# A change to a kernel

A Trainium2 kernel in raw Bass. Each change is traced through the code before it is run; then its result is given, and at the end why.

## The inputs

From the reference program:

~~~python
D_MODEL = 1024
BATCH = 1
SEQ = 512
DEPTH = 2
CHUNK = 64
N_MIXERS = 4
Q_BLOCK = 128
EPS = 1e-6
SUBLN_EPS = 1e-5
NEG = -1e30
N_BUCKETS = 32
MAX_DISTANCE = 128
N_ATT_HEADS = 8
DA_HEADS = N_ATT_HEADS
DA_DIM = D_MODEL // (2 * DA_HEADS)
DA_VDIM = 2 * DA_DIM
CONV_WIDTH = 31
SA_HEADS = N_ATT_HEADS
SA_DIM = D_MODEL // SA_HEADS
SA_LATENT = 256
IDX_HEADS = 8
IDX_DIM = 64
TOPK_MAX = 256
SA_QBLOCK = 64
SA_IN = D_MODEL + SA_LATENT + IDX_HEADS * IDX_DIM + IDX_DIM + IDX_HEADS
SG_CHUNK = 128
SG_WIDTH = 2 * D_MODEL
SG_GROUPS = 8
FFN_DIM = 2816
FFN_CONV = 3
kernel_name = "hybrid_streaming_interleaved_trunk"
~~~

The reference program's inputs, by name, type and shape:

~~~text
x: float32 [1, 512, 1024]
c: float32 [1, 1024]
rel_table: float32 [32, 8]
ada_w: float32 [2, 1024, 6144]
ada_b: float32 [2, 6144]
norm_g: float32 [2, 2, 1024]
final_g: float32 [1024]
da_w_in: float32 [1, 1024, 3072]
da_lam: float32 [1, 4, 64]
da_subln_g: float32 [1, 128]
da_w_out: float32 [1, 1024, 1024]
cv_w_pw1: float32 [1, 1024, 2048]
cv_b_pw1: float32 [1, 2048]
cv_w_dw: float32 [1, 31, 1024]
cv_b_dw: float32 [1, 1024]
cv_ln_g: float32 [1, 1024]
cv_ln_b: float32 [1, 1024]
cv_w_pw2: float32 [1, 1024, 1024]
cv_b_pw2: float32 [1, 1024]
sa_w_in: float32 [0, 1024, 1864]
sa_kv_g: float32 [0, 256]
sa_w_uk: float32 [0, 256, 8, 128]
sa_w_uv: float32 [0, 256, 8, 128]
sa_w_out: float32 [0, 1024, 1024]
sg_w_in: float32 [0, 1024, 4096]
sg_b_in: float32 [0, 4096]
sg_ln_g: float32 [0, 2048]
sg_ln_b: float32 [0, 2048]
sg_w_s: float32 [0, 8, 128, 128]
sg_b_s: float32 [0, 8, 128]
sg_w_out: float32 [0, 2048, 1024]
sg_b_out: float32 [0, 1024]
ff_w_up: float32 [2, 1024, 5632]
ff_w_dw: float32 [2, 3, 5632]
ff_b_dw: float32 [2, 5632]
ff_w_down: float32 [2, 2816, 1024]
~~~

## The kernel

This version passes the check below. Parts that the changes do not touch are left out, as marked.

~~~python
from contextlib import ExitStack
from math import exp
import numpy as np
import concourse.bass as bass
from concourse import mybir
F32 = mybir.dt.float32
F32R = mybir.dt.float32r
ALU = mybir.AluOpType
ACT = mybir.ActivationFunctionType
P = 128
D = 1024
S = 512
DK = D // P
HEADS = 8
HD = D // (2 * HEADS)
QT = S // P
CHUNK = 64
FF = 2816
FM = FF // P
TAPS = 31
N_BUCKETS = 32
EPS = 1e-6
# ... lines 23 to 33 left out
for _name, _n in (("c", DK), ("ada_b", 96), ("norm_g", 32), ("final_g", DK), ("subln_g", 1),
                  ("b_pw1", 16), ("b_dw", 8), ("ln_g", 8), ("ln_b", 8), ("b_pw2", 8),
                  ("w_dw", 8 * TAPS), ("ff", 2 * FM * 8)):
    PARAMS[_name] = PARAM_COLS
    PARAM_COLS += _n
class Phase:
    def __init__(self, group, tile, per_group, groups):
        self.group, self.tile, self.per_group, self.groups = group, tile, per_group, groups
        self.bodies = groups // 2
# ... lines 43 to 47 left out
OUT = HEAD.after(2, DK // 2)
UP0 = OUT.after(2, FM)
DOWN0 = UP0.after(3, DK)
PW1 = DOWN0.after(2, DK)
PW2 = PW1.after(2, DK // 2)
UP1 = PW2.after(2, FM)
DOWN1 = UP1.after(3, DK)
# ... lines 55 to 67 stand in the diff
    def body(self, i):
        self.i, self.n = i, 0
    def loop(self, step):
        self.start, self.n, self.step = self.start + self.n, 0, step
    def tick(self):
        self.n += 1
        return 1
    def now(self, back=0):
        v = self.start + self.n - back
        return v + self.i * self.step if self.step else v
    def end_loop(self, bodies):
        assert self.n == self.step, (self.n, self.step)
        self.start += bodies * self.step
        self.step, self.i, self.n = 0, 0, 0
def trunk(nc, w_tiles, ada_w, params, x_in, consts, table, lam, scratch, out):
    with ExitStack() as ctx:
# ... lines 84 to 87 left out
        def sb(name, shape, dtype=F32):
            t = at(name, shape, dtype, cursor[0])
            offset_of[name] = cursor[0]
            cursor[0] += (4 * int(np.prod(shape[1:])) + 63) // 64 * 64
            return t
        def sem(name):
            return ctx.enter_context(nc.semaphore(name))
# ... lines 95 to 101 left out
        ident = sb("ident", [P, P])
        ones = sb("ones", [P, P])
# ... lines 104 to 130 left out
        bias = sb("bias", [P, HEADS, S])
# ... lines 132 to 155 left out
        ada_late = at("ada_late", [P, 4, 2, S], F32, h_base)
        acc_late = at("acc_late", [P, S], F32, h_base + 4 * 2 * S * 4)
        cursor[0] = big
        u_pad = sb("u_pad", [P, 2, TAPS - 1 + S])
        y = sb("y", [P, DK, S])
        acc_a = sb("acc_a", [P, S])
        acc_b = sb("acc_b", [P, S])
# ... lines 163 to 169 stand in the diff
        SC, PT, OB = 3, 5, 7
        params_in, consts_in = sem("params_in"), sem("consts_in")
        x_landed = [sem(f"x_landed{n}") for n in range(4)]
        raw_landed = [sem("raw_landed0"), sem("raw_landed1")]
        ada_first_landed = [sem(f"ada_first_landed{n}") for n in range(4)]
        ada_landed = [sem(f"ada_landed{n}") for n in range(2)]
        ada_mid_landed = [sem(f"ada_mid_landed{n}") for n in range(2)]
# ... lines 177 to 185 left out
        sq_ready = sem("sq_ready")
        log_ready = sem("log_ready")
        rms_ready = sem("rms_ready")
        h_hi_ready = sem("h_hi_ready")
        qk_hi, v_copied, v_hi_done = sem("qk_hi"), sem("v_copied"), sem("v_hi_done")
        exps = sem("exps")
        pt_hi_done = sem("pt_hi_done")
# ... lines 193 to 198 stand in the diff
        q_done, k_done, sc_done, pt_done = sem("q_done"), sem("k_done"), sem("sc_done"), sem("pt_done")
        o_done, ms_done, ysum_mm, dsq_mm = sem("o_done"), sem("ms_done"), sem("ysum_mm"), sem("dsq_mm")
        dve_step = sem("dve_step")
        dve_setup = sem("dve_setup")
        ada_used = sem("ada_used")
        sq_added = sem("sq_added")
        t_ready, h_ready = sem("t_ready"), sem("h_ready")
        sc_read = sem("sc_read")
        pt_read = sem("pt_read")
        qk_lo, p_ready, o_normed = sem("qk_lo"), sem("p_ready"), sem("o_normed")
# ... lines 209 to 215 stand in the diff
            return prm[:, bass.ds(n + PARAMS[name], 1)]
        def mcol(n):
            return mod[:, n:n + 1] if isinstance(n, int) else mod[:, bass.ds(n, 1)]
        def tile_of(t, n):
            return t[:, n, :] if isinstance(n, int) else t[:, bass.ds(n, 1), :].rearrange("p o s -> p (o s)")
        def f(t):
            return t.bitcast(F32)
        def lin(i, base, step):
            return base + step * i if isinstance(i, int) else i * step + base
        def piece(t, n):
            return t[n] if isinstance(n, int) else t[bass.ds(n, 1)].rearrange("o p n -> p (o n)")
        EPS5, NEG_LAM, SUB_G, EPS6, LSUM, LEXP = 0, 1, 2, 3, 4, 6
        GATE_COL = 40
        NM, SM, RS = 8, 16, 24
        def sm(n, k=1):
            return small[:, n:n + k]
# ... lines 232 to 239 left out
        def _(sp):
# ... lines 241 to 245 left out
            def load_tile(ph, i, l):
                pg = ph.per_group
                if not (isinstance(i, int) and ph.tile + 2 * pg * i + l < 2):
# ... lines 249 to 262 left out
            def load_ada(it, c, n):
                if not (isinstance(it, int) and it == 0 and c == 0 and n < 2):
# ... lines 265 to 267 left out
            with sp.Fori(0, 3) as it:
# ... lines 269 to 291 left out
            with sp.Fori(1, MID + 1) as i:
# ... lines 293 to 297 left out
            with sp.Fori(MID + 1, UP0.bodies) as i:
# ... lines 299 to 303 left out
            with sp.Fori(1, DOWN0.bodies) as i:
# ... lines 305 to 308 left out
            for l in range(4):
                load_tile(PW1, 0, l)
                load_late(DOWN0.bodies - 1, l)
            with sp.Fori(1, PW1.bodies) as i:
                for l in range(4):
                    load_tile(PW1, i, l)
            for ph in (PW2, UP1, DOWN1):
                with sp.Fori(0, ph.bodies) as i:
# ... lines 317 to 323 left out
        def _(pool):
            nc.gpsimd.memset(ones[:], 1.0).then_inc(ones_ready, 1)
            def lo_tile(ph, i, l):
# ... lines 327 to 329 left out
                nc.gpsimd.tensor_tensor(w_lo[:, slot, 0:k], w_raw[:, (ph.tile + l) % 2, 0:k],
                                        f(w_hi[:, slot, 0:k]), ALU.subtract).then_inc(lo_done, 1)
            def conv_part(i, c):
                pool.wait_ge(prod_ready, lin(i, POOL_TAPS * c + 2, 2 * POOL_TAPS))
                pool.wait_ge(y_ready, lin(i, c + 1, 2))
                b = POOL_TAPS * c
                nc.gpsimd.tensor_tensor(acc_p[:], prod[:, b % 3], prod[:, (b + 1) % 3],
                                        ALU.add).then_inc(pool_conv, 2)
                for n in range(2, POOL_TAPS):
                    pool.wait_ge(prod_ready, lin(i, b + n + 1, 2 * POOL_TAPS))
                    pool.wait_ge(pool_conv, lin(i, b + n, 2 * POOL_TAPS))
                    nc.gpsimd.tensor_tensor(acc_p[:], acc_p[:], prod[:, (b + n) % 3],
                                            ALU.add).then_inc(pool_conv, 1)
            def bias_copy(g, par):
                nc.gpsimd.tensor_copy(tmps[par][:], tile_of(bias, g)).then_inc(bias_ready, 1)
# ... lines 345 to 347 left out
            for h in range(HEADS):
                nc.gpsimd.tensor_tensor(bias[:, h, S - P:S], bias[:, h, S - P:S], mask, ALU.add)\
# ... lines 350 to 354 left out
            with pool.Fori(0, 3) as it:
# ... lines 356 to 360 left out
            for ph in (OUT, UP0, DOWN0):
                with pool.Fori(0, ph.bodies) as i:
                    for l in range(2 * ph.per_group):
                        lo_tile(ph, i, l)
            for l in range(4):
                lo_tile(PW1, 0, l)
            with pool.Fori(0, PW1.bodies - 1) as i:
# ... lines 368 to 371 left out
            for c in range(2):
                for l in (2 * c, 2 * c + 1):
                    lo_tile(PW2, 0, l)
                conv_part(PW1.bodies - 1, c)
            for l in range(4):
                lo_tile(PW2, 1, l)
            for ph in (UP1, DOWN1):
                with pool.Fori(0, ph.bodies) as i:
# ... lines 380 to 382 left out
        def _(act):
            act.dma_start(tab[:], table).then_inc(consts_in, 16)
            act.dma_start(ident[:], consts[:, RELS_PAD + 2 * P:RELS_PAD + 3 * P]).then_inc(consts_in, 16)
# ... lines 386 to 388 left out
            def split_tile(ph, i, l):
# ... lines 390 to 393 left out
                nc.scalar.activation(w_hi[:, slot, 0:k], w_raw[:, t % 2, 0:k], ACT.Copy).then_inc(hi_done, 1)
# ... lines 395 to 401 left out
            nc.scalar.activation(rel_rows[:, 0:S], psum[0:HEADS, PT, :], ACT.Copy).then_inc(pt_read, 1)
            act.wait_ge(pt_done, 2)
            nc.scalar.activation(rel_rows[:, S:RELS_PAD], psum[0:HEADS, PT + 1, 0:RELS_PAD - S], ACT.Copy)\
              .then_inc(pt_read, 1)
            act.wait_ge(pt_read, 2)
            act.dma_start(scratch, rel_rows[:]).then_inc(rel_out, 16)
            def inverse_rms(n):
                if n:
                    act.wait_ge(sum_mm, n)
                else:
# ... lines 412 to 418 stand in the diff
                if m >= 2:
                    act.wait_ge(sq_added, m - 1)
                nc.scalar.activation(tmps[m % 2][:], x[:, m], ACT.Square).then_inc(sq_ready, 1)
            inverse_rms(0)
            def hi_of_h(n, m):
                act.wait_ge(t_ready, 8 * n + m + 1)
                nc.scalar.activation(h_hi[:, m], turns[m % 3], ACT.Identity,
                                     bias=mod[:, SHIFT[n] + m:SHIFT[n] + m + 1]).then_inc(h_hi_ready, 1)
# ... lines 427 to 431 left out
            nc.scalar.activation(sm(LEXP, 2), sm(LSUM, 2), ACT.Exp).then_inc(ms_read, 1)
            act.wait_ge(rel_out, 16)
            act.dma_start(bias[:], bass.AP(scratch.tensor, 0, [[1, P], [RELS_PAD, HEADS], [1, S]])).then_inc(rel_back, 16)
# ... lines 435 to 445 left out
            def qk_hi_of(it, c, par):
                act.wait_ge(q_done, lin(it, c + 1, 2))
                nc.scalar.activation(q_hi[:, par], psum[:, 0], ACT.Copy, scale=HD ** -0.5).then_inc(qk_hi, 1)
                act.wait_ge(k_done, lin(it, c + 1, 2))
                nc.scalar.activation(k_hi[:, par], psum[:, 1], ACT.Copy).then_inc(qk_hi, 1)
            qk_hi_of(0, 0, 0)
            for h in range(HEADS):
                act.wait_ge(pt_done, 3 + h)
                nc.scalar.activation(bias[:, h], psum[:, PT + h % 2], ACT.Copy).then_inc(pt_read, 1)
                if h == 1:
                    split_tile(HEAD, 0, 5)
            def attend_act(it, c, splits, next_qk):
                def exp_of(i, mp):
                    act.wait_ge(sc_read, lin(it, SC0 + 8 * c + 2 * i + mp + 1, 16))
                    nc.scalar.activation(z_of(i, mp), z_of(i, mp), ACT.Exp, bias=sm(NM + 2 * i + mp), scale=-1.0,
                                         accum_out=sm(SM + 2 * i + mp)).then_inc(exps, 1)
                def pt_hi_of(i):
                    act.wait_ge(pt_done, lin(it, PT0 + 5 * c + 2 + i, 10))
                    nc.scalar.activation(pt_hi[:, 0:i + 1, P * i:P * (i + 1)],
                                         psum[:, PT + (i + 1) % 2, 0:P * (i + 1)].rearrange("p (j q) -> p j q", q=P),
                                         ACT.Copy).then_inc(pt_hi_done, 1)
                splits = list(splits)
                act.wait_ge(used, lin(it, c + 1, 2))
                nc.scalar.activation(v_t[:], psum[:, 2], ACT.Copy).then_inc(v_copied, 1)
# ... lines 470 to 472 left out
                nc.scalar.activation(v_hi[:].rearrange("p j d -> p (j d)"), psum[:, PT], ACT.Copy).then_inc(v_hi_done, 1)
# ... lines 474 to 492 left out
                nc.scalar.activation(tile_of(o_t, lin(it, c, 2)), psum[:, OB], ACT.Copy).then_inc(o_copied, 1)
                act.wait_ge(o_normed, lin(it, c + 1, 2))
                nc.scalar.activation(o_sq[:], psum[:, OB], ACT.Square).then_inc(o_squared, 1)
                act.wait_ge(ms_done, lin(it, c + 1, 2))
                nc.scalar.activation(o_sq[:], psum[:, OB], ACT.Ln, bias=sm(EPS5), scale=1.0 / (2 * HD)).then_inc(ms_read, 1)
                act.wait_ge(ms_read, lin(it, c + 2, 2))
                nc.scalar.activation(o_sq[:], o_sq[:], ACT.Exp, scale=-0.5).then_inc(o_inv, 1)
            with act.Fori(0, 3) as it:
# ... lines 501 to 504 left out
            for m in range(DK):
                act.wait_ge(o_normed, m + 2)
                nc.scalar.activation(h_hi[:, m], o_t[:, m], ACT.Copy).then_inc(h_hi_ready, 1)
            def squares(i, c, base, per_group):
                for j in range(per_group):
# ... lines 510 to 512 left out
                    nc.scalar.activation(tmps[n % 2][:], tile_of(x, lin(i, n, 2 * per_group)),
                                         ACT.Square).then_inc(sq_ready, 1)
            def residual_phase(ph, then, base, per_group):
                if ph.bodies > 1:
                    with act.Fori(0, ph.bodies - 1) as i:
# ... lines 518 to 520 left out
                for c in range(2):
                    squares(ph.bodies - 1, c, base, per_group)
                    if then:
                        split_group(then, 0, c)
            def up_phase(ph, then, layer):
                def group(i, c, nxt):
                    act.wait_ge(used, lin(i, ph.group + c + 1, 2))
                    act.wait_ge(taps_done, lin(i, FM * layer + c + 1, 2))
                    nc.scalar.activation(pad_g[:, 2:S + 2], psum[:, 2 * c], ACT.Copy).then_inc(pad_ready, 1)
                    nc.scalar.activation(pad_v[:, 2:S + 2], psum[:, 2 * c + 1], ACT.Copy).then_inc(pad_ready, 1)
# ... lines 531 to 533 left out
                with act.Fori(0, ph.bodies - 1) as i:
                    for c in range(2):
                        group(i, c, (ph, i + 1, c))
                for c in range(2):
                    group(ph.bodies - 1, c, (then, 0, c))
            residual_phase(OUT, UP0, 0, 2)
            norm_act(1)
            up_phase(UP0, DOWN0, 0)
            residual_phase(DOWN0, PW1, DK, 1)
            norm_act(2)
            def conv_group(i, c, nxt):
                act.wait_ge(used, lin(i, PW1.group + c + 1, 2))
                if not (isinstance(i, int) and i == 0 and c == 0):
                    act.wait_ge(u_ready, lin(i, c, 2))
# ... lines 548 to 553 stand in the diff
                    if not (isinstance(i, int) and i == 0 and b < 3):
                        act.wait_ge(pool_conv, lin(i, b - 2, 2 * POOL_TAPS))
                    nc.scalar.activation(prod[:, b % 3], u_pad[:, c, n:n + S], ACT.Copy,
                                         scale=col("w_dw", lin(i, TAPS * c + n, 2 * TAPS))).then_inc(prod_ready, 1)
            for c in range(2):
                conv_group(0, c, (PW1, 1, c))
# ... lines 560 to 574 stand in the diff
                act.wait_ge(ln_silu, m + 1)
                nc.scalar.activation(h_hi[:, m], y[:, m], ACT.Copy).then_inc(h_hi_ready, 1)
            residual_phase(PW2, UP1, 2 * DK, 2)
            norm_act(3)
            up_phase(UP1, DOWN1, 1)
            residual_phase(DOWN1, None, 3 * DK, 1)
            norm_act(4)
        @block.tensor
        def _(pe):
            def mm3(dst, slot, k, rhs_hi, rhs_lo, first, last):
                nc.tensor.matmul(dst, w_hi[:, slot, k], rhs_hi, start=first, stop=False)
                nc.tensor.matmul(dst, w_hi[:, slot, k], rhs_lo, start=False, stop=False)
                return nc.tensor.matmul(dst, w_lo[:, slot, k], rhs_hi, start=False, stop=last)
            def weights_ready(ph, i, c, tiles):
                pe.wait_ge(lo_done, lin(i, ph.tile + ph.per_group * c + tiles, 2 * ph.per_group))
            def ada_product(bank, *totals):
                for j in range(4):
                    for n, total in enumerate(totals):
                        last = nc.tensor.matmul(psum[:, bank, j:j + 1], total[:, P * j:P * (j + 1)], ones[:, 0:1],
                                                start=(n == 0), stop=(n == len(totals) - 1))
                last.then_inc(ada_mm, 1)
# ... lines 596 to 599 left out
            def square_sum(n):
                pe.wait_ge(sq_added, DK * (n + 1))
                nc.tensor.matmul(psum[:, OB], ones[:], rms[:], start=True, stop=True).then_inc(sum_mm, 1)
# ... lines 603 to 607 left out
            def turn_bias(h):
# ... lines 609 to 611 left out
                nc.tensor.matmul(psum[:, PT + h % 2], flip, bias[:, h], start=True, stop=True).then_inc(pt_done, 1)
            pe.wait_ge(ones_ready, 1)
            for m in range(DK):
                pe.wait_ge(sq_ready, m + 1)
                nc.tensor.matmul(psum[:, OB], ones[:], tmps[m % 2][:], start=(m == 0),
# ... lines 617 to 619 left out
            def head_products(it, c, steps, base=0):
# ... lines 621 to 624 left out
                if not (isinstance(it, int) and it == 0 and base + c == 0):
                    pe.wait_ge(qk_lo, lin(it, 2 * (c + base), 4))
                for k in range(DK):
                    if isinstance(it, int) and it == 0 and base + c == 0:
# ... lines 629 to 635 left out
                    for step in steps.get(k, ()):
                        step()
                weights_ready(ph, i2, cc, 3)
                if not (isinstance(it, int) and it == 0 and base + c == 0):
                    pe.wait_ge(v_copied, h)
                for k in range(DK):
# ... lines 642 to 644 left out
                    for step in steps.get(DK + k, ()):
                        step()
            def attention_steps(it, c):
# ... lines 648 to 662 left out
                def turn_v():
                    pe.wait_ge(v_copied, lin(it, c + 1, 2))
                    entry_free(0)
                    for j in range(QT):
                        last = nc.tensor.transpose(psum[:, PT, P * j:P * (j + 1)], v_t[:, P * j:P * (j + 1)], ident[:])
                    last.then_inc(pt_done, 1)
                def turn_p(i):
                    pe.wait_ge(p_ready, lin(it, 4 * c + i + 1, 8))
                    entry_free(1 + i)
                    for j in range(i + 1):
                        last = nc.tensor.transpose(psum[:, PT + (i + 1) % 2, P * j:P * (j + 1)],
                                                   z_of(i, 0)[:, P * j:P * (j + 1)], ident[:])
                    last.then_inc(pt_done, 1)
                def output():
                    pe.wait_ge(pt_read, lin(it, PT0 + 6 * c + 5, 12))
                    pe.wait_ge(ms_read, lin(it, c + 1, 2))
                    for j in range(QT):
# ... lines 680 to 682 left out
                        last = nc.tensor.matmul(dst, v_lo[:, j], pt_hi[:, j, P * j:S], start=False, stop=(j == QT - 1))
                    last.then_inc(o_done, 1)
# ... lines 685 to 688 left out
                def mean_square():
                    pe.wait_ge(o_squared, lin(it, c + 1, 2))
                    nc.tensor.matmul(psum[:, OB], ones[:], o_sq[:], start=True, stop=True).then_inc(ms_done, 1)
                return {0: (turn_v, lambda: scores(0)), 1: (lambda: scores(1),), 2: (lambda: scores(2),),
                        3: (lambda: scores(3), lambda: turn_p(0)), 5: (lambda: turn_p(1),), 7: (lambda: turn_p(2),),
                        9: (lambda: turn_p(3),), 12: (output,), 13: (ada,), 15: (mean_square,)}
            beside = {DK + k: (lambda h=k: turn_bias(h),) for k in range(DK)}
            head_products(0, 0, beside)
            with pe.Fori(0, 3) as it:
                head_products(it, 0, attention_steps(it, 0), base=1)
                head_products(it, 1, attention_steps(it, 1), base=1)
            head_products(3, 0, attention_steps(3, 0), base=1)
# ... lines 701 to 713 stand in the diff
                    pair(ph, 0, c, ready)
                with pe.Fori(1, ph.bodies) as i:
                    for c in range(2):
                        pe.wait_ge(bank_sem, lin(i, bank_at + bank_step * (c - 1), 2 * bank_step))
                        pair(ph, i, c)
            def down(ph, layer):
                def group(i, c):
                    weights_ready(ph, i, c, 3)
                    n = 0
                    for j in range(3):
                        for k in range(DOWN_K[j]):
                            if isinstance(i, int) and i == 0 and c == 0:
                                pe.wait_ge(act_ready, FM * layer + n + 2)
                            last = mm3(psum[:, 2 * c], 3 * c + j, k, a_hi[:, n], a_lo[:, n], n == 0, n == FM - 1)
                            n += 1
                    last.then_inc(used, 1)
# ... lines 730 to 735 left out
            pairs(OUT, DK, x_done, 0, 2)
            square_sum(1)
            def late_ada(total, first, n):
                pe.wait_ge(ada_used, lin(n, 8 * (first + 1), 8))
                pe.wait_ge(sc_read, lin(n, LATE0 + first - MID_CH, 1))
                ada_product(4, total[:])
            def up0_pair(i, c):
                pe.wait_ge(pad_ready, lin(i, 2 * (c - 1), 4))
                pair(UP0, i, c)
            for c in range(2):
                pair(UP0, 0, c, 2 * DK)
            with pe.Fori(1, MID + 1) as i:
# ... lines 748 to 750 left out
            with pe.Fori(MID + 1, UP0.bodies) as i:
                for c in range(2):
                    up0_pair(i, c)
            group = down(DOWN0, 0)
            with pe.Fori(1, DOWN0.bodies) as i:
                for c in range(2):
                    pe.wait_ge(x_done, lin(i, DK + c - 1, 2))
                    group(i, c)
                    if c == 0:
# ... lines 760 to 774 stand in the diff
            group = down(DOWN1, 1)
            with pe.Fori(1, DOWN1.bodies) as i:
                for c in range(2):
                    pe.wait_ge(x_done, lin(i, 3 * DK + c - 1, 2))
                    group(i, c)
            square_sum(4)
        @block.vector
        def _(dve):
            own = Count()
            V = nc.vector
            V.memset(sm(EPS5), SUBLN_EPS).then_inc(dve_step, own.tick())
            V.memset(sm(EPS6), EPS).then_inc(dve_step, own.tick())
            def lambda_sums():
                dve.wait_ge(consts_in, 64)
                dve.wait_ge(params_in, 16)
                V.tensor_tensor(lam_p[:], lam_t[:, 0:4:2], lam_t[:, 1:4:2], ALU.mult).then_inc(dve_step, own.tick())
                dve.wait_ge(dve_step, own.now())
                V.reduce_sum(sm(LSUM, 2), lam_p[:], mybir.AxisListType.X).then_inc(dve_setup, 1)
                V.tensor_scalar(sm(SUB_G), col("subln_g"), 1.0 - LAMBDA_INIT, None, ALU.mult).then_inc(o_normed, 1)
            def add_squares(n, buf):
                dve.wait_ge(sq_ready, n)
                V.tensor_tensor(rms[:], rms[:], tmps[buf][:], ALU.add).then_inc(sq_added, 1)
            dve.wait_ge(dve_step, own.now())
            def ada_part(buf, k, total, first_at):
                scalar = cact[:, k:k + 1]
                if k == 0:
                    V.tensor_scalar(total, buf, scalar, None, ALU.mult).then_inc(ada_used, 1)
                else:
                    dve.wait_ge(ada_used, first_at)
                    V.scalar_tensor_tensor(out=total, in0=buf, scalar=scalar, in1=total,
                                           op0=ALU.mult, op1=ALU.add).then_inc(ada_used, 1)
            def first_chunk(ch):
                for n in range(4):
                    p = 4 * ch + n
                    dve.wait_ge(ada_first_landed[p % 4], 16 * (p // 4 + 1))
                    for kk in range(2):
# ... lines 811 to 813 left out
                        if n == 0:
                            V.tensor_scalar(total, ada_first[:, p % 4, kk], cact[:, k:k + 1], None, ALU.mult)\
                             .then_inc(ada_used, 1)
                        else:
                            dve.wait_ge(ada_used, 2 * p + kk - 1)
                            V.scalar_tensor_tensor(out=total, in0=ada_first[:, p % 4, kk], scalar=cact[:, k:k + 1],
                                                   in1=total, op0=ALU.mult, op1=ALU.add).then_inc(ada_used, 1)
            def first_out(ch):
                to = FIRST_AT[ch]
                dve.wait_ge(ada_mm, ch + 1)
                V.tensor_tensor(mod[:, to:to + 4], psum[:, SC + ch % 2, 0:4],
                                prm[:, PARAMS["ada_b"] + to:PARAMS["ada_b"] + to + 4], ALU.add).then_inc(sc_read, 1)
            def gain_of(n, lo, hi):
                s, g = SHIFT[n] + DK, PARAMS["norm_g"] + DK * n
                V.tensor_scalar(gain[:, n, lo:hi], mod[:, s + lo:s + hi], 1.0, None, ALU.add)\
                 .then_inc(dve_step, own.tick())
                dve.wait_ge(dve_step, own.now())
                V.tensor_tensor(gain[:, n, lo:hi], gain[:, n, lo:hi], prm[:, g + lo:g + hi], ALU.mult)\
                 .then_inc(dve_step, own.tick())
                dve.wait_ge(dve_step, own.now())
            def norm_tiles(n, lo, hi):
                for m in range(lo, hi + 1):
                    if m < hi:
                        if m >= 3:
                            dve.wait_ge(h_ready, HI_AT[n] + m - 2)
                        V.scalar_tensor_tensor(out=turns[m % 3], in0=x[:, m], scalar=gain[:, n, m:m + 1],
                                               in1=rms[:], op0=ALU.mult, op1=ALU.mult).then_inc(t_ready, 1)
                    if m > lo:
                        dve.wait_ge(h_hi_ready, HI_AT[n] + m)
                        V.scalar_tensor_tensor(out=h_lo[:, m - 1], in0=turns[(m - 1) % 3],
                                               scalar=mod[:, SHIFT[n] + m - 1:SHIFT[n] + m],
                                               in1=f(h_hi[:, m - 1]), op0=ALU.add, op1=ALU.subtract)\
# ... lines 846 to 864 left out
            V.tensor_tensor(sm(NEG_LAM), sm(LEXP + 1), sm(LEXP), ALU.subtract).then_inc(dve_step, own.tick())
            dve.wait_ge(dve_step, own.now())
            V.tensor_scalar(sm(NEG_LAM), sm(NEG_LAM), -LAMBDA_INIT, None, ALU.add).then_inc(dve_step, own.tick())
            def norm(n):
# ... lines 869 to 874 left out
                for m in range(DK):
                    V.scalar_tensor_tensor(out=x[:, m], in0=x[:, m], scalar=col("final_g", m),
                                           in1=rms[:], op0=ALU.mult, op1=ALU.mult).then_inc(t_ready, 1)
            def qk_lo_of(it, c, par):
                dve.wait_ge(qk_hi, lin(it, 2 * c + 1, 4))
                V.scalar_tensor_tensor(out=q_lo[:, par], in0=psum[:, 0], scalar=HD ** -0.5, in1=f(q_hi[:, par]),
                                       op0=ALU.mult, op1=ALU.subtract).then_inc(qk_lo, 1)
                dve.wait_ge(qk_hi, lin(it, 2 * c + 2, 4))
                V.tensor_tensor(k_lo[:, par], psum[:, 1], f(k_hi[:, par]), ALU.subtract).then_inc(qk_lo, 1)
            qk_lo_of(0, 0, 0)
            def attend(it, c, next_qk):
                def logits(i):
                    dve.wait_ge(sc_done, lin(it, 8 * c + 2 * i + 2, 16))
                    V.memset(sm(GATE_COL + QT * c + i), 0.0).then_inc(dve_step, own.tick())
                    for mp in range(2):
                        w = P * (i + 1)
                        V.tensor_tensor_reduce(z_of(i, mp), psum[:, SC + mp, 0:w],
                                               tmps[c][:, S - w:S], -1.0, HUGE, ALU.add, ALU.min,
                                               sm(NM + 2 * i + mp)).then_inc(sc_read, 1)
                def mix(i):
                    dve.wait_ge(exps, lin(it, 8 * c + 2 * i + 2, 16))
                    V.reciprocal(sm(RS + 2 * i, 2), sm(SM + 2 * i, 2)).then_inc(dve_step, own.tick())
                    dve.wait_ge(dve_step, own.now())
                    V.tensor_scalar(z_of(i, 1), z_of(i, 1), sm(RS + 2 * i + 1), sm(NEG_LAM), ALU.mult, ALU.mult)\
                     .then_inc(dve_step, own.tick())
                    dve.wait_ge(dve_step, own.now())
                    V.scalar_tensor_tensor(out=z_of(i, 0), in0=z_of(i, 0), scalar=sm(RS + 2 * i), in1=z_of(i, 1),
                                           op0=ALU.mult, op1=ALU.add).then_inc(p_ready, 1)
                def pt_lo_of(i):
                    dve.wait_ge(pt_hi_done, lin(it, 4 * c + i + 1, 8))
                    cols = slice(P * i, P * (i + 1))
                    V.tensor_tensor(pt_lo[:, 0:i + 1, cols],
                                    psum[:, PT + (i + 1) % 2, 0:P * (i + 1)].rearrange("p (j q) -> p j q", q=P),
                                    f(pt_hi[:, 0:i + 1, cols]), ALU.subtract).then_inc(pt_read, 1)
# ... lines 909 to 917 left out
                V.tensor_tensor(v_lo[:].rearrange("p j d -> p (j d)"), psum[:, PT],
                                f(v_hi[:].rearrange("p j d -> p (j d)")), ALU.subtract).then_inc(pt_read, 1)
# ... lines 920 to 939 left out
                ab = prm[:, b4:b4 + 4] if isinstance(it, int) else prm[:, bass.ds(b4, 4)]
                V.tensor_tensor(to, psum[:, PT + 1, 0:4], ab, ALU.add).then_inc(pt_read, 1)
                dve.wait_ge(o_inv, lin(it, c + 1, 2))
                o_g = tile_of(o_t, lin(it, c, 2))
                V.scalar_tensor_tensor(out=o_g, in0=o_g, scalar=sm(SUB_G), in1=o_sq[:],
                                       op0=ALU.mult, op1=ALU.mult).then_inc(o_normed, 1)
            own.loop(24)
            with dve.Fori(0, 3) as it:
                own.body(it)
                attend(it, 0, (it, 1, 1))
                attend(it, 1, (it + 1, 0, 0))
            own.end_loop(3)
# ... lines 952 to 956 left out
            for m in range(DK):
                dve.wait_ge(h_hi_ready, DK + m + 1)
                V.tensor_tensor(h_lo[:, m], o_t[:, m], f(h_hi[:, m]), ALU.subtract).then_inc(h_ready, 1)
            def clear_sum(n):
                dve.wait_ge(t_ready, DK * n)
                V.memset(rms[:], 0.0).then_inc(dve_step, own.tick())
                dve.wait_ge(dve_step, own.now())
# ... lines 964 to 968 left out
            def residual(i, c, ph, base, per_group, gate):
                dve.wait_ge(used, lin(i, ph.group + c + 1, 2))
                for j in range(per_group):
                    n = per_group * c + j
                    xt = tile_of(x, lin(i, n, 2 * per_group))
                    V.scalar_tensor_tensor(out=xt, in0=psum[:, 2 * c + j], scalar=mcol(lin(i, gate + n, 2 * per_group)),
                                           in1=xt, op0=ALU.mult, op1=ALU.add).then_inc(x_done, 1)
# ... lines 976 to 983 left out
            def late_out(first, n):
                dve.wait_ge(ada_mm, lin(n, first + 1, 1))
                c4 = lin(n, 4 * first, 4)
                to = mod[:, c4:c4 + 4] if isinstance(n, int) else mod[:, bass.ds(c4, 4)]
                b4 = lin(n, PARAMS["ada_b"] + 4 * first, 4)
                ab = prm[:, b4:b4 + 4] if isinstance(n, int) else prm[:, bass.ds(b4, 4)]
                V.tensor_tensor(to, psum[:, 4, 0:4], ab, ALU.add).then_inc(sc_read, 1)
            def up(layer):
                def group(i, c):
                    w = [col("ff", lin(i, 8 * (FM * layer + c) + n, 16)) for n in range(8)]
                    dve.wait_ge(pad_ready, lin(i, 2 * (FM * layer + c) + 1, 4))
                    V.tensor_scalar(tmp0[:], pad_g[:, 2:S + 2], w[2], w[3], ALU.mult, ALU.add)\
                     .then_inc(dve_step, own.tick())
                    dve.wait_ge(pad_ready, lin(i, 2 * (FM * layer + c) + 2, 4))
                    dve.wait_ge(act_ready, lin(i, FM * layer + c + 1, 2))
                    V.tensor_scalar(tmp1[:], pad_v[:, 2:S + 2], w[6], w[7], ALU.mult, ALU.add)\
                     .then_inc(dve_step, own.tick())
                    dve.wait_ge(dve_step, own.now(back=1))
                    V.scalar_tensor_tensor(out=tmp0[:], in0=pad_g[:, 1:S + 1], scalar=w[1], in1=tmp0[:],
                                           op0=ALU.mult, op1=ALU.add).then_inc(dve_step, own.tick())
                    dve.wait_ge(dve_step, own.now(back=1))
                    V.scalar_tensor_tensor(out=tmp1[:], in0=pad_v[:, 1:S + 1], scalar=w[5], in1=tmp1[:],
                                           op0=ALU.mult, op1=ALU.add).then_inc(dve_step, own.tick())
                    dve.wait_ge(dve_step, own.now(back=1))
                    V.scalar_tensor_tensor(out=tmp0[:], in0=pad_g[:, 0:S], scalar=w[0], in1=tmp0[:],
                                           op0=ALU.mult, op1=ALU.add).then_inc(conv_g, 1)
                    dve.wait_ge(dve_step, own.now())
                    V.scalar_tensor_tensor(out=tmp1[:], in0=pad_v[:, 0:S], scalar=w[4], in1=tmp1[:],
                                           op0=ALU.mult, op1=ALU.add).then_inc(taps_done, 1)
                    dve.wait_ge(silu_done, lin(i, FM * layer + c + 1, 2))
                    dve.wait_ge(taps_done, lin(i, FM * layer + c + 2, 2))
                    V.tensor_tensor(tmp1[:], tmp0[:], tmp1[:], ALU.mult).then_inc(dve_step, own.tick())
                    dve.wait_ge(dve_step, own.now())
                    m = lin(i, c, 2)
                    V.tensor_copy(tile_of(a_hi, m), tmp1[:]).then_inc(dve_step, own.tick())
                    dve.wait_ge(dve_step, own.now())
                    V.tensor_tensor(tile_of(a_lo, m), tmp1[:], f(tile_of(a_hi, m)), ALU.subtract)\
                     .then_inc(act_ready, 1)
                if layer == 0:
# ... lines 1023 to 1026 left out
                    own.loop(12)
                    with dve.Fori(1, MID) as i:
                        own.body(i - 1)
# ... lines 1030 to 1034 left out
                    own.end_loop(MID - 1)
# ... lines 1036 to 1038 left out
                first = MID + 1 if layer == 0 else 0
                own.loop(12)
                with dve.Fori(first, FM // 2) as i:
                    own.body(i - first)
                    for c in range(2):
                        group(i, c)
                own.end_loop(FM // 2 - first)
            clear_sum(1)
            for i in range(OUT.bodies):
# ... lines 1048 to 1052 left out
            def down0(i, first):
                residual(i, 0, DOWN0, DK, 1, GATE[1])
                if not first:
# ... lines 1056 to 1061 left out
            with dve.Fori(1, DOWN0.bodies) as i:
                down0(i, False)
            late_out(LATE_CH, DOWN0.bodies - 1)
            V.tensor_tensor(gated_bias[:], mod[:, GATE[2]:GATE[2] + DK],
                            prm[:, PARAMS["b_pw2"]:PARAMS["b_pw2"] + DK], ALU.mult).then_inc(dve_step, own.tick())
            norm(2)
            for m in range(DK):
# ... lines 1069 to 1075 stand in the diff
                                       in1=sig[:], op0=ALU.add, op1=ALU.mult).then_inc(u_ready, 1)
# ... lines 1077 to 1113 stand in the diff
                V.tensor_tensor(h_lo[:, m], y[:, m], f(h_hi[:, m]), ALU.subtract).then_inc(h_ready, 1)
            clear_sum(3)
            for i in range(PW2.bodies):
                for c in range(2):
                    residual(i, c, PW2, 2 * DK, 2, GATE[2])
            norm(3)
            up(1)
            clear_sum(4)
            with dve.Fori(0, DOWN1.bodies) as i:
# ... lines 1123 to 1139 left out
def kernel(**inputs):
# ... lines 1141 to 1149 left out
    def down_tiles(w):
        t = np.zeros((DK, 3, P, D), np.float32)
# ... lines 1152 to 1156 left out
        return t.reshape(3 * DK, P, D)
    pairs = lambda n: [m + n * j for m in range(n) for j in range(2)]
    w_tiles = np.concatenate([
        tiles(a["da_w_in"][0], [m + HEADS * j for m in range(HEADS) for j in range(3)]),
        tiles(a["da_w_out"][0], list(range(DK))),
        tiles(a["ff_w_up"][0], pairs(FM)), down_tiles(a["ff_w_down"][0]),
        tiles(a["cv_w_pw1"][0], pairs(DK)), tiles(a["cv_w_pw2"][0], list(range(DK))),
        tiles(a["ff_w_up"][1], pairs(FM)), down_tiles(a["ff_w_down"][1])])
# ... lines 1165 to 1168 left out
    w_dw = a["cv_w_dw"][0].reshape(TAPS, DK, P).transpose(2, 1, 0)
    params = np.concatenate([columns(a[n]) if n != "w_dw" else w_dw.reshape(P, -1) for n in (
        "c", "ada_b", "norm_g", "final_g", "da_subln_g", "cv_b_pw1", "cv_b_dw", "cv_ln_g", "cv_ln_b",
        "cv_b_pw2", "w_dw")] + [ff.reshape(P, -1)], axis=1)
# ... lines 1173 to 1184 left out
    return np.ascontiguousarray(got.transpose(2, 1, 0).reshape(1, S, D))
~~~

## The check

Each version is built for the chip and then run in the instruction-level simulator with its race detector on. The run must end, and the outputs must be finite and agree with the reference within bounds. A version can fail by a data race, a semaphore race, a deadlock, NaN or inf, wrong values, a read of memory that it has not written, or a refusal by the build. The simulator fills memory that was never written with NaN and refuses most reads of bytes that still belong to an earlier tile. The race detector takes semaphore waits and drains, with what follows from them, as order. Queue order serves between TensorE's matmuls and transposes, except in the row-tile case below; on another engine it does not order a compute instruction's write after an earlier compute instruction's read, whatever the distance. It also counts as data races, when nothing orders them, two engines on one PSUM bank and 32-partition quadrant, reads included; two matmuls from different row tiles of one tiling mode into one bank and quadrant; and two Pool instructions in which different Q7 cores both read or both write the same 16 partitions, the cores being counted from each operand's start partition. A wait on an engine's compute instruction covers its earlier compute instructions. Most reads of SBUF or PSUM bytes last written under another tensor's name are refused, padding included.

## Change 1, to the kernel above

~~~diff
--- before.py
+++ after.py
@@ -55,13 +55,16 @@
 HEAD_FROM_2 = Phase(2, 6, 3, HEADS - 2)
 PW1_FROM_2 = Phase(PW1.group + 2, PW1.tile + 4, 2, DK - 2)
 LATE0 = 4 + 8 * HEADS
+SQ_ORDER = (4, 5, 0, 1, 2, 3, 6, 7)
 FIRST_AT = (0, DK, DK // 2, DK + DK // 2)
 MID = 8
 MID_CH, LATE_CH = 12, 12 + MID
 SHIFT = (0, 24, 48, 72)
 GATE = (16, 40, 64, 88)
 HI_AT = (0, 2 * DK, 3 * DK, 5 * DK)
-POOL_TAPS = 9
+POOL_TAPS, PE_TAPS = 9, 4
+DVE_FROM = POOL_TAPS + PE_TAPS
+SHIFT_TILES = 3
 class Count:
     def __init__(self):
         self.start, self.step, self.i, self.n = 0, 0, 0, 0
@@ -163,7 +166,10 @@
         acc_p = sb("acc_p", [P, S])
         prod = sb("prod", [P, 3, S])
         sig = sb("sig", [P, S])
-        mean = sb("mean", [P, S])
+        diag = sb("diag", [P, 2, PE_TAPS, P])
+        shift = sb("shift", [P, S])
+        delta = sb("delta", [P, S])
+        rstd = sb("rstd", [P, S])
         dev_sq = sb("dev_sq", [P, 2, S])
         assert cursor[0] <= end
         psum = ctx.enter_context(nc.psum_tensor("psum", [P, 8, S], F32))
@@ -193,6 +199,7 @@
         o_copied, o_squared, ms_read, o_inv = sem("o_copied"), sem("o_squared"), sem("ms_read"), sem("o_inv")
         pad_ready, silu_done = sem("pad_ready"), sem("silu_done")
         sig_ready, prod_ready = sem("sig_ready"), sem("prod_ready")
+        diag_ready = sem("diag_ready")
         devsq_ready, ln_rstd, ln_silu = sem("devsq_ready"), sem("ln_rstd"), sem("ln_silu")
         used = sem("used")
         sum_mm, ada_mm = sem("sum_mm"), sem("ada_mm")
@@ -209,7 +216,8 @@
         x_done = sem("x_done")
         conv_g, taps_done, act_ready = sem("conv_g"), sem("taps_done"), sem("act_ready")
         u_ready, y_ready = sem("u_ready"), sem("y_ready")
-        dev_ready, ln_inv, ln_t = sem("dev_ready"), sem("ln_inv"), sem("ln_t")
+        taps_mm = sem("taps_mm")
+        shift_ready, dev_ready, var_ready, ln_t = sem("shift_ready"), sem("dev_ready"), sem("var_ready"), sem("ln_t")
         def col(name, n=0):
             if isinstance(n, int):
                 return prm[:, PARAMS[name] + n:PARAMS[name] + n + 1]
@@ -412,7 +420,7 @@
                     act.wait_ge(sq_added, DK)
                     act.wait_ge(dve_step, 2)
                 nc.scalar.activation(rms[:], psum[:, OB], ACT.Ln, bias=sm(EPS6), scale=1.0 / D).then_inc(log_ready, 1)
-                act.wait_ge(log_ready, n + 1)
+                act.wait_ge(log_ready, n + 1 if n < 3 else n + 2)
                 nc.scalar.activation(rms[:], rms[:], ACT.Exp, scale=-0.5).then_inc(rms_ready, 1)
             for m in range(DK):
                 act.wait_ge(x_landed[m // 2], 16)
@@ -548,6 +556,12 @@
                 nc.scalar.activation(sig[:], psum[:, 2 * c + 1], ACT.Sigmoid,
                                      bias=col("b_pw1", lin(i, DK + c, 2))).then_inc(sig_ready, 1)
                 split_group(*nxt)
+                if not (isinstance(i, int) and i == 0):
+                    act.wait_ge(taps_mm, lin(i, c - 1, 2))
+                for n in range(PE_TAPS):
+                    nc.scalar.activation(diag[:, c, n], ident[:], ACT.Copy,
+                                         scale=col("w_dw", lin(i, TAPS * c + POOL_TAPS + n, 2 * TAPS)))\
+                      .then_inc(diag_ready, 1)
                 act.wait_ge(u_ready, lin(i, c + 1, 2))
                 for n in range(POOL_TAPS):
                     b = POOL_TAPS * c + n
@@ -560,15 +574,24 @@
             with act.Fori(1, PW1.bodies - 1) as i:
                 for c in range(2):
                     conv_group(i, c, (PW1, i + 1, c))
+            def dev_square(n):
+                m = SQ_ORDER[n]
+                if m >= DK // 2:
+                    act.wait_ge(y_ready, m + 2)
+                else:
+                    act.wait_ge(dev_ready, m + 1)
+                if n >= 2:
+                    act.wait_ge(dsq_mm, n - 1)
+                nc.scalar.activation(dev_sq[:, n % 2], y[:, m], ACT.Square).then_inc(devsq_ready, 1)
             for c in range(2):
+                dev_square(c)
                 conv_group(PW1.bodies - 1, c, (PW2, 0, c))
-            for m in range(DK):
-                act.wait_ge(dev_ready, m + 1)
-                if m >= 2:
-                    act.wait_ge(dsq_mm, m - 1)
-                nc.scalar.activation(dev_sq[:, m % 2], y[:, m], ACT.Square).then_inc(devsq_ready, 1)
-            act.wait_ge(ln_inv, 1)
-            nc.scalar.activation(mean[:], mean[:], ACT.Sqrt).then_inc(ln_rstd, 1)
+            for n in range(2, DK):
+                dev_square(n)
+            act.wait_ge(var_ready, 1)
+            nc.scalar.activation(rstd[:], rstd[:], ACT.Ln, bias=sm(EPS6)).then_inc(log_ready, 1)
+            act.wait_ge(log_ready, 4)
+            nc.scalar.activation(rstd[:], rstd[:], ACT.Exp, scale=-0.5).then_inc(ln_rstd, 1)
             for m in range(DK):
                 act.wait_ge(ln_t, m + 1)
                 nc.scalar.activation(y[:, m], y[:, m], ACT.Silu, bias=col("ln_b", m)).then_inc(ln_silu, 1)
@@ -701,13 +724,16 @@
             for _, steps in sorted(attention_steps(3, 1).items()):
                 for step in steps:
                     step()
-            def pair(ph, i, c, ready=None):
+            def pair(ph, i, c, ready=None, beside=()):
                 weights_ready(ph, i, c, 2)
                 for k in range(DK):
                     if ready is not None:
                         pe.wait_ge(h_ready, ready + k + 1)
                     for j in range(2):
                         last = mm3(psum[:, 2 * c + j], 3 * c + j, k, h_hi[:, k], h_lo[:, k], k == 0, k == DK - 1)
+                    if k == DK // 2 - 1:
+                        for step in beside:
+                            step()
                 last.then_inc(used, 1)
             def pairs(ph, ready, bank_sem, bank_at, bank_step):
                 for c in range(2):
@@ -760,15 +786,46 @@
                         late_ada(acc_late, LATE_CH, i - 1)
             late_ada(acc_late, LATE_CH, DOWN0.bodies - 1)
             square_sum(2)
-            pairs(PW1, 3 * DK, u_ready, 0, 1)
-            for m in range(DK):
+            def pe_taps(t):
+                pe.wait_ge(diag_ready, PE_TAPS * (t + 1))
+                pe.wait_ge(u_ready, t + 1)
+                if t >= 2:
+                    pe.wait_ge(y_ready, t)
+                for n in range(PE_TAPS):
+                    tap = POOL_TAPS + n
+                    last = nc.tensor.matmul(psum[:, 6 + t % 2], diag[:, t % 2, n], u_pad[:, t % 2, tap:tap + S],
+                                            start=(n == 0), stop=(n == PE_TAPS - 1))
+                last.then_inc(taps_mm, 1)
+            def shift_sum(m):
                 pe.wait_ge(y_ready, m + 2)
-                last = nc.tensor.matmul(psum[:, 4], ones[:], y[:, m], start=(m == 0), stop=(m == DK - 1))
-            last.then_inc(ysum_mm, 1)
-            for m in range(DK):
-                pe.wait_ge(devsq_ready, m + 1)
-                nc.tensor.matmul(psum[:, 5], ones[:], dev_sq[:, m % 2], start=(m == 0),
-                                 stop=(m == DK - 1)).then_inc(dsq_mm, 1)
+                last = nc.tensor.matmul(psum[:, 4], ones[:], y[:, m], start=(m == 0), stop=(m == SHIFT_TILES - 1))
+                if m == SHIFT_TILES - 1:
+                    last.then_inc(ysum_mm, 1)
+            def dev_sums(n):
+                m = SQ_ORDER[n]
+                if m >= DK // 2:
+                    pe.wait_ge(y_ready, m + 2)
+                else:
+                    pe.wait_ge(dev_ready, m + 1)
+                last = nc.tensor.matmul(psum[:, 5], ones[:], y[:, m], start=(n == 0), stop=(n == DK - 1))
+                if n == DK - 1:
+                    last.then_inc(ysum_mm, 1)
+                pe.wait_ge(devsq_ready, n + 1)
+                pe.wait_ge(shift_ready, 1)
+                nc.tensor.matmul(psum[:, 4], ones[:], dev_sq[:, n % 2], start=(n == 0),
+                                 stop=(n == DK - 1)).then_inc(dsq_mm, 1)
+            for t in range(DK):
+                beside = [lambda t=t: pe_taps(t - 1)] if t else []
+                if 2 <= t < 2 + SHIFT_TILES:
+                    beside.append(lambda t=t: shift_sum(t - 2))
+                if t >= DK - 2:
+                    beside.append(lambda t=t: dev_sums(t - (DK - 2)))
+                if t >= 2:
+                    pe.wait_ge(u_ready, t - 1)
+                pair(PW1, t // 2, t % 2, 3 * DK if t < 2 else None, beside)
+            pe_taps(DK - 1)
+            for n in range(2, DK):
+                dev_sums(n)
             pairs(PW2, 4 * DK, x_done, 2 * DK, 2)
             square_sum(3)
             pairs(UP1, 5 * DK, pad_ready, 2 * FM, 2)
@@ -1069,7 +1126,7 @@
                 V.tensor_scalar(x[:, m], x[:, m], gated_bias[:, m:m + 1], None, ALU.add).then_inc(dve_step, own.tick())
             V.memset(u_pad[:, :, 0:TAPS - 1], 0.0).then_inc(y_ready, 1)
             dve.wait_ge(y_ready, 1)
-            def conv(i, c):
+            def conv(i, c, shifted):
                 w = [col("w_dw", lin(i, TAPS * c + n, 2 * TAPS)) for n in range(TAPS)]
                 dve.wait_ge(sig_ready, lin(i, c + 1, 2))
                 V.scalar_tensor_tensor(out=u_pad[:, c, TAPS - 1:], in0=psum[:, 2 * c], scalar=col("b_pw1", lin(i, c, 2)),
@@ -1077,37 +1134,53 @@
                 dve.wait_ge(u_ready, lin(i, c + 1, 2))
                 V.tensor_scalar(acc_a[:], u_pad[:, c, TAPS - 1:TAPS - 1 + S], w[TAPS - 1], col("b_dw", lin(i, c, 2)),
                                 ALU.mult, ALU.add).then_inc(dve_step, own.tick())
-                V.tensor_scalar(acc_b[:], u_pad[:, c, TAPS - 2:TAPS - 2 + S], w[TAPS - 2], None, ALU.mult)\
-                 .then_inc(dve_step, own.tick())
-                for n in range(TAPS - 3, POOL_TAPS - 1, -1):
+                if shifted:
+                    V.scalar_tensor_tensor(out=acc_b[:], in0=u_pad[:, c, TAPS - 2:TAPS - 2 + S], scalar=w[TAPS - 2],
+                                           in1=shift[:], op0=ALU.mult, op1=ALU.subtract).then_inc(dve_step, own.tick())
+                    m = lin(i, c - DK // 2, 2)
+                    V.tensor_tensor(tile_of(y, m), tile_of(y, m), shift[:], ALU.subtract).then_inc(dev_ready, 1)
+                else:
+                    V.tensor_scalar(acc_b[:], u_pad[:, c, TAPS - 2:TAPS - 2 + S], w[TAPS - 2], None, ALU.mult)\
+                     .then_inc(dve_step, own.tick())
+                for n in range(TAPS - 3, DVE_FROM - 1, -1):
                     total = acc_a if n % 2 == 0 else acc_b
                     dve.wait_ge(dve_step, own.now(back=1))
                     V.scalar_tensor_tensor(out=total[:], in0=u_pad[:, c, n:n + S], scalar=w[n], in1=total[:],
                                            op0=ALU.mult, op1=ALU.add).then_inc(dve_step, own.tick())
+                dve.wait_ge(taps_mm, lin(i, c + 1, 2))
+                dve.wait_ge(dve_step, own.now(back=1))
+                V.tensor_tensor(acc_a[:], acc_a[:], psum[:, 6 + c], ALU.add).then_inc(dve_step, own.tick())
                 dve.wait_ge(dve_step, own.now())
                 V.tensor_tensor(acc_a[:], acc_a[:], acc_b[:], ALU.add).then_inc(dve_step, own.tick())
                 dve.wait_ge(pool_conv, lin(i, POOL_TAPS * (c + 1), 2 * POOL_TAPS))
                 dve.wait_ge(dve_step, own.now())
                 V.tensor_tensor(tile_of(y, lin(i, c, 2)), acc_a[:], acc_p[:], ALU.add).then_inc(y_ready, 1)
-            own.loop(2 * (TAPS - POOL_TAPS + 1))
-            with dve.Fori(0, PW1.bodies) as i:
-                own.body(i)
-                for c in range(2):
-                    conv(i, c)
-            own.end_loop(PW1.bodies)
-            dve.wait_ge(ysum_mm, 1)
-            V.tensor_scalar(mean[:], psum[:, 4], 1.0 / D, None, ALU.mult).then_inc(dve_step, own.tick())
+            for first, shifted in ((0, False), (PW1.bodies // 2, True)):
+                own.loop(2 * (TAPS - DVE_FROM + 2))
+                with dve.Fori(first, first + PW1.bodies // 2) as i:
+                    own.body(i - first)
+                    for c in range(2):
+                        conv(i, c, shifted)
+                own.end_loop(PW1.bodies // 2)
+                if not shifted:
+                    dve.wait_ge(ysum_mm, 1)
+                    V.tensor_scalar(shift[:], psum[:, 4], 1.0 / (P * SHIFT_TILES), None, ALU.mult)\
+                     .then_inc(shift_ready, 1)
+                    dve.wait_ge(shift_ready, 1)
+            dve.wait_ge(ysum_mm, 2)
+            V.tensor_scalar(delta[:], psum[:, 5], 1.0 / D, None, ALU.mult).then_inc(dve_step, own.tick())
+            dve.wait_ge(dve_step, own.now())
+            V.tensor_tensor(rstd[:], delta[:], delta[:], ALU.mult).then_inc(dve_step, own.tick())
+            dve.wait_ge(dsq_mm, DK)
+            dve.wait_ge(dve_step, own.now())
+            V.scalar_tensor_tensor(out=rstd[:], in0=psum[:, 4], scalar=1.0 / D, in1=rstd[:],
+                                   op0=ALU.mult, op1=ALU.subtract).then_inc(var_ready, 1)
+            for m in range(DK):
+                V.tensor_tensor(y[:, m], y[:, m], delta[:], ALU.subtract).then_inc(dve_step, own.tick())
+            dve.wait_ge(ln_rstd, 1)
             dve.wait_ge(dve_step, own.now())
             for m in range(DK):
-                V.tensor_tensor(y[:, m], y[:, m], mean[:], ALU.subtract).then_inc(dev_ready, 1)
-            dve.wait_ge(dsq_mm, DK)
-            dve.wait_ge(dev_ready, DK)
-            V.tensor_scalar(mean[:], psum[:, 5], 1.0 / D, EPS, ALU.mult, ALU.add).then_inc(dve_step, own.tick())
-            dve.wait_ge(dve_step, own.now())
-            V.reciprocal(mean[:], mean[:]).then_inc(ln_inv, 1)
-            dve.wait_ge(ln_rstd, 1)
-            for m in range(DK):
-                V.scalar_tensor_tensor(out=y[:, m], in0=y[:, m], scalar=col("ln_g", m), in1=mean[:],
+                V.scalar_tensor_tensor(out=y[:, m], in0=y[:, m], scalar=col("ln_g", m), in1=rstd[:],
                                        op0=ALU.mult, op1=ALU.mult).then_inc(ln_t, 1)
             for m in range(DK):
                 dve.wait_ge(h_hi_ready, 4 * DK + m + 1)
~~~

### Trace

**Step 1. The hunks in order.**
- Constants: `SQ_ORDER`, `PE_TAPS = 4`, `DVE_FROM = 13`, `SHIFT_TILES = 3`.
- SBUF: `mean` goes; `diag` (4096 B), `shift`, `delta`, `rstd` (2048 B each) come.
- Semaphores: `diag_ready`, `taps_mm`, `shift_ready`, `var_ready` come; `ln_inv` goes.
- `inverse_rms`: the `log_ready` target is offset from n = 3.
- ACT: `diag` builds in `conv_group`, reordered `dev_square`, Ln/Exp in place of Sqrt.
- PE: `pair` gains `beside`; PW1 is unrolled over t = 0..7; `pe_taps` uses banks 6/7, `shift_sum` bank 4, `dev_sums` banks 5 and 4.
- DVE: 16 chained taps instead of 20, a PSUM add, two loops, the shift, and a new variance formula.

**Step 2. Space.** The net growth is 8192 B. From `u_pad` the region now sums to 4352+16384+6144+6144+2048+4096+6144+4096 = 49408 B. `end` is in left-out lines, so the total cannot be formed, and the printed lines give no ground for a refusal.

**Step 3. DVE tick count.** One `conv` ticks acc_a 1, acc_b 1, n = 28..13 16, PSUM add 1, final add 1: 20. `own.loop(2 * (31 - 13 + 2))` is 40, so the assert holds. The `dev_ready` subtract in the shifted form does not tick. Each loop advances `start` by 2*40, and the second uses `i - 2`. Tap 13 lands in acc_b; the following `own.now(back=1)` covers tap 14 in acc_a, which the PSUM add reads. The full `own.now()` then covers both accumulators.

**Step 4. `diag`: who writes and when is it reused?** Group t writes `diag[:, t%2]` after `taps_mm >= t-1` for t ≥ 2 (i = 1, c = 0 gives 1; i = 3, c = 1 gives 6). Count t-1 is `pe_taps(t-2)`, the last reader of that half. PE reads after `diag_ready >= 4(t+1)`. The scale column is `TAPS*c + 9 + n`, matching tap 9+n. A diagonal stationary operand yields w[p]*u[p]. `ident` is first read by ACT here; PE has transposed with it, and `used` orders ACT after PE. PE's own wait on `consts_in` is not among the printed lines.

**Step 5. Banks 6 and 7.** `pe_taps(t)` waits `y_ready >= t` for t ≥ 2. The memset gives 1 and y(t) gives t+2, so t means y(t-2) is written, after the PSUM add of t-2. For t = 0, `u_ready >= 1` covers DVE's old bank 6 reads. For t = 1, bank 7 was last read by ACT's Ln in `inverse_rms(2)`; `diag_ready >= 8` follows it on ACT. While DVE reads bank 6+c, PE's next tap product targets the other bank. `square_sum(3)` reaches bank 7 only after `sq_added`, incremented on DVE after conv(7).

**Step 6. `u_pad` reuse.** conv(t) overwrites `u_pad[:, c]` last read by PE in `pe_taps(t-2)`. conv(t-2) already waited `taps_mm >= t-1`, and ACT's product reads are covered by its `pool_conv` wait. The zero columns precede `u_ready` on DVE.

**Step 7. Can PE, DVE, ACT and Pool wait in a ring?**
- t = 0: pair(0) gives `used`; ACT does sig, split, diag(0); DVE gives u(0). `pe_taps(0)` sits in pair(1). conv(0) waits `taps_mm >= 1`, and pair(1) needs only its weights, split before.
- t = 4: pair(4) waits `u_ready >= 3`, runs `pe_taps(3)`, then `shift_sum(2)` on `y_ready >= 4`, y(2), whose taps ran in pair(3). DVE finishes conv(3), takes `ysum_mm >= 1`, and writes `shift`. conv(4) then gives `u_ready >= 5`, which `pe_taps(4)` in pair(5) needs.
- t = 6: `pe_taps(5)`, then `dev_sums(0)` (m = 4) needs `y_ready >= 6` and `devsq_ready >= 1`. ACT issues `dev_square(0)` before conv_group(6), so it does not need pair(6).
- t = 7: `pe_taps(6)` precedes `dev_sums(1)`, which needs `dev_square(1)` after the products of 6. Those need Pool's conv_part(6), which waits `y_ready >= 7`, y(5), fed by `pe_taps(5)` in pair(6). PW2's tiles are split in conv_group(6) before the products.
- `pe_taps(7)` follows pair(7), and conv_group(7) needs only `used` from that pair.

Pool's interleaving inside its PW1 loop is left out. The printed tail puts low tiles before `conv_part`, and no printed wait closes a ring.

**Step 8. PW1 banks 0..3.** `u_ready >= t-1` for t ≥ 2 is u(t-2), after DVE read bank 2c and, through `sig_ready`, ACT read 2c+1. The open group at k = 3 shares no bank with the inserted matmuls, so a `first_mm` there clears none of its bits; the Trainium skill limits the zero region to one bank.

**Step 9. Banks 4 and 5.** `shift_sum` starts at m = 0 and stops at m = 2. DVE reads bank 4 after `ysum_mm >= 1`. The first square sum starts there only after `shift_ready >= 1`. Bank 5 is read after `ysum_mm >= 2`, bank 4 after `dsq_mm >= 8`. Late_out's bank 4 read precedes y(0) on DVE, which `shift_sum(0)` awaits.

**Step 10. `y` in place.** y[0..2] are read by PE before `ysum_mm` 1; subtraction follows. Is y(3) seen by DVE's own subtract in conv(7)? `dve.wait_ge(shift_ready, 1)` is on a later DVE instruction and covers it. m = 2i+c-4 runs 0..3. y(4..7) receive the shift through acc_b as w*u - shift, once. `dev_square` and `dev_sums` wait `dev_ready >= m+1` for m < 4 and `y_ready >= m+2` otherwise. The delta subtraction comes after `ysum_mm` 2 and `dsq_mm` 8, which imply `devsq_ready` 8, so every reader has finished. `dev_sq` half n%2 is reused at `dsq_mm >= n-1`, the matmul of n-2.

**Step 11. Does the arithmetic hold?** SQ_ORDER contains all eight tiles once. delta = sum(y-shift)/1024; variance = square sum/1024 - delta². `op1=subtract` gives that order. `EPS6` equals EPS, and exp(-0.5 ln) gives the inverse root. Any shift is valid in exact arithmetic; in float32 it should lie near the mean, as a mean over 384 rows likely does. Each DVE operation has at most one PSUM input.

**Step 12. `log_ready` and `rstd`.** inverse_rms 0, 1, 2 give 3; the layer norm gives 4 and waits 4; n = 3 waits 5, n = 4 waits 6. ACT takes `rstd` after `var_ready`; DVE reads it after `ln_rstd`. The delta subtractions do not touch it and are covered by `own.now()` before the gain pass. The removed `ln_inv` and `dev_ready >= DK` waits guarded instructions that are gone.

**Step 13. Weighing.** No fault follows from the printed lines. The riskiest access is the restart of bank 4 by square sums after DVE's shift read; `pe.wait_ge(shift_ready, 1)` closes it. The next is the mid-pair `dev_sums(1)` ring, opened by `dev_square(c)` standing before `conv_group`. Residual doubt lies in the unseen `end`, overlays and Pool loop. The forecast is a pass.

Verdict before the run: it passes the check (chance of passing: 86 in 100).

### Result

The version passed the check.

## Why change 1 passed

A near version deadlocked:

~~~text
DeadlockException: Deadlock detected!
simulate(): machine quiescent with 7 timeline(s) still parked — deadlock:
  Core 0: ACT waits for PE, PE waits for ACT.
  The program has branches, so an instruction said to be still to come may never run.
  Core 0: ACT is stuck at I-2222 (EventSemaphore, just before kernel.py:556): used (Sem151) is 48 and must be >= 49. PE I-4721 (Matmult, kernel.py:610) would add 1, but comes 25 instructions after I-4696, where PE is stuck; 13 more instructions would add to it.
[cut]
~~~

From that version to this one:

~~~diff
--- before.py
+++ after.py
@@ -585,6 +585,6 @@
                 nc.scalar.activation(dev_sq[:, n % 2], y[:, m], ACT.Square).then_inc(devsq_ready, 1)
             for c in range(2):
+                dev_square(c)
                 conv_group(PW1.bodies - 1, c, (PW2, 0, c))
-                dev_square(c)
             for n in range(2, DK):
                 dev_square(n)
~~~

The easiest break was a ring between ACT and PE at `pair(PW1, 3, 0, ...)`. Its `used` increment stands after `beside`, and there `dev_sums(0)` waits `devsq_ready >= 1`. In this version `dev_square(c)` stands before `conv_group(PW1.bodies - 1, c, (PW2, 0, c))`. Since `SQ_ORDER[0]` is 4, `dev_square(0)` needs only `y_ready >= 6`, which is y(4). That tile's PE taps are issued in the sixth pair, so PE can reach the wait with its increment obtainable.

The near version puts `conv_group` first. The groups before PW1 number 8 + 4 + 22 + 8 = 42, so `conv_group(3, 0, ...)` waits `used >= 42 + 1 + 6 = 49`. The message shows ACT stuck at exactly that, with `used` at 48: six PW1 pairs are finished. PE is stuck 25 instructions before I-4721, the matmul that would raise it. The printed message does not name PE's semaphore; it is likely `devsq_ready`, whose first increment was queued on ACT behind the `used` wait. The rule comes from the code: each queue issues in order, so a wait in front of an increment blocks it. The square for c = 1 has the same need before `used >= 50`, and the same order serves it.

On a chip. No chip run of this version is shown, and a pass in the simulator leaves that open.

The trace in hindsight. The forecast was right. Step 7 decided it: "ACT issues `dev_square(0)` before conv_group(6), so it does not need pair(6)".

Step 7 also says "pair(1) needs only its weights". It waits `h_ready` too, and its `pe_taps(0)` waits `diag_ready >= 4` and `u_ready >= 1`; the same step supplies the last two.

Step 12 says the removed waits "guarded instructions that are gone". `dev_ready >= DK` also ordered the mean subtractions before the gain pass, which remains; `own.now()` after `ln_rstd` now does that.

The pass settles, in the simulator, the doubts that rested on left-out lines: `end` in step 2, PE's `consts_in` wait in step 4 and Pool's loop in step 7.

To carry over. When matmuls that wait on another engine are placed inside a group before its completion increment, check that the other engine issues the increment they need before its own wait for that group, above all in peeled last trips.
